# A change to a kernel

A Trainium2 kernel in Tile. Each change is traced through the code before it is run; then its result is given, and at the end why.

## The inputs

From the reference program:

~~~python
D_MODEL = 1024
BATCH = 1
SEQ = 128
DEPTH = 2
DEC_BATCH = 1
DEC_SEQ = 1024
PAST_LEN = 128
GRID_W = 64
N_EVEN = (DEPTH + 1) // 2
N_ODD = DEPTH // 2
EPS = 1e-6
H_A = 4
DH_A = D_MODEL // 8
W_A = H_A * DH_A
CHUNK_A = 128
FORGET_BIAS = 3.0
HQ_B = 8
HKV_B = 2
G_B = HQ_B // HKV_B
DH_B = D_MODEL // 16
W_B = HQ_B * DH_B
QBLOCK = 128
ROPE_THETA = 10000.0
H_C = 16
DH_C = D_MODEL // 16
W_C = H_C * DH_C
WIN_R_MAX = 8
WIN_C = 16
EVEN_SIZES = (W_A, W_A, W_A, W_A, 4 * H_A, W_B, HKV_B * DH_B, HKV_B * DH_B, W_A + W_B)
IN_EVEN = 4 * W_A + 4 * H_A + W_B + 2 * HKV_B * DH_B + W_A + W_B
IN_ODD = 4 * W_C
kernel_name = 'hybrid_mlstm_gqa_natten_diffusion_step'
_drawn_inputs = setup_inputs
def setup_inputs(seed: int = 0) -> dict:
    key = jax.random.key(seed)
    ks = jax.random.split(key, 32)
    nrm = lambda k, shape, s=1.0: s * jax.random.normal(k, shape, jnp.float32)
    gate_offset = jnp.tile(jnp.repeat(jnp.array([0.0, FORGET_BIAS], jnp.float32), H_A), 2)
    return {
        'x_prompt': nrm(ks[0], (BATCH, SEQ, D_MODEL)),
        'x_sample': nrm(ks[1], (DEC_BATCH, DEC_SEQ, D_MODEL)),
        'state_mlstm_C': nrm(ks[2], (DEC_BATCH, N_EVEN, 2, H_A, DH_A, DH_A), 0.1),
        'state_mlstm_n': nrm(ks[3], (DEC_BATCH, N_EVEN, 2, H_A, DH_A), 0.1),
        'state_mlstm_m': nrm(ks[4], (DEC_BATCH, N_EVEN, 2, H_A)),
        'cache_gqa_k': nrm(ks[5], (DEC_BATCH, N_EVEN, HKV_B, PAST_LEN, DH_B)),
        'cache_gqa_v': nrm(ks[6], (DEC_BATCH, N_EVEN, HKV_B, PAST_LEN, DH_B)),
        'cache_na_k': nrm(ks[7], (DEC_BATCH, N_ODD, H_C, PAST_LEN, DH_C)),
        'cache_na_v': nrm(ks[8], (DEC_BATCH, N_ODD, H_C, PAST_LEN, DH_C)),
        'c': nrm(ks[9], (DEC_BATCH, D_MODEL)),
        'c_ctx': nrm(ks[10], (D_MODEL,)),
        'w_mod': nrm(ks[11], (DEPTH, D_MODEL, 3 * D_MODEL), 0.5 * D_MODEL ** -0.5),
        'b_mod': nrm(ks[12], (DEPTH, 3 * D_MODEL), 0.01),
        'g_pre': 1.0 + nrm(ks[13], (DEPTH, D_MODEL), 0.05),
        'g_post': 1.0 + nrm(ks[14], (DEPTH, D_MODEL), 0.05),
        'w_in_ab': nrm(ks[15], (N_EVEN, D_MODEL, IN_EVEN), D_MODEL ** -0.5),
        'b_gates_ab': gate_offset + nrm(ks[16], (N_EVEN, 4 * H_A), 0.1),
        'g_hnorm_a': 1.0 + nrm(ks[17], (N_EVEN, W_A), 0.05),
        'g_qnorm_b': 1.0 + nrm(ks[18], (N_EVEN, DH_B), 0.05),
        'g_knorm_b': 1.0 + nrm(ks[19], (N_EVEN, DH_B), 0.05),
        'w_out_ab': nrm(ks[20], (N_EVEN, W_A + W_B, D_MODEL), (W_A + W_B) ** -0.5),
        'w_in_c': nrm(ks[21], (N_ODD, D_MODEL, IN_ODD), D_MODEL ** -0.5),
        'rpb_c': nrm(ks[22], (N_ODD, H_C, 2 * WIN_R_MAX - 1, 2 * WIN_C - 1), 0.1),
        'w_out_c': nrm(ks[23], (N_ODD, W_C, D_MODEL), W_C ** -0.5),
    }
def setup_inputs(seed=0):
    import zlib
    import numpy as np
    out = dict(_drawn_inputs(seed))
    spreads = {}
    factors = {'state_mlstm_C': 5.92,
     'state_mlstm_n': 21.922,
     'state_mlstm_m': 6.874,
     'cache_gqa_k': 8.0,
     'cache_gqa_v': 6.962,
     'g_post': 2.746,
     'g_hnorm_a': 4.561,
     'g_qnorm_b': 8.0,
     'rpb_c': 4.813}
    for name, (base, spread) in spreads.items():
        noise = np.random.default_rng([zlib.crc32(name.encode()), seed]).standard_normal(out[name].shape)
        drawn = base * np.exp(spread * noise) if base else spread * noise
        out[name] = __import__('jax').numpy.asarray(drawn.astype(out[name].dtype))
    for name, factor in factors.items():
        out[name] = (out[name] * factor).astype(out[name].dtype)
    return out
~~~

## The kernel

This version passes the check below. Parts that the changes do not touch are left out, as marked.

~~~python
from contextlib import ExitStack, contextmanager
import numpy as np
import concourse.bass as bass
import concourse.tile as tile
from concourse import mybir
from concourse._compat import with_exitstack
F32 = mybir.dt.float32
F32R = mybir.dt.float32r
AF = mybir.ActivationFunctionType
ALU = mybir.AluOpType
AX = mybir.AxisListType
PSUM = bass.MemoryType.PSUM
DRAM = bass.MemoryType.DRAM
P = 128
D = 1024
KB = D // P
T = 1152
NT = 9
NC = 3
CW = 384
HA = 4
DHB = 64
EPS = 1e-6
NEG = -1e30
NSLOT = 34
BANKS = {"pj": 2, "s": 3, "tr": 1, "ptr": 1, "o": 1}
TOKG = ((2576, 256, "kv"), (2064, 256, "q0"), (2320, 256, "q1"))
def chunk_order(d):
    return list(range(8)) if d == 0 else list(range(7, -1, -1))
class Kern:
    def __init__(self, ctx, tc, a, dbg):
        self.tc, self.nc, self.a, self.dbg = tc, tc.nc, a, dbg
        mk = lambda n, **k: ctx.enter_context(tc.tile_pool(name=n, bufs=1, **k))
        self.cp = mk("const")
        self.up = mk("slots")
        self.wp = mk("stage")
        self.sp = mk("small")
        self.dp = mk("scratch", space=DRAM)
        self.pp = mk("psum", space=PSUM)
        self.uid = 0
        self.flip = 0
        self.turn = self.turn5 = 0
    @contextmanager
    def phase(self, n, *tags):
        with self.tc.tile_pool(name=self.name(n), bufs=1, reuse_waits="tile") as tp:
            self.tp = tp
            for t in tags:
                self.t(*t)
            yield
    def name(self, n):
        self.uid += 1
        return f"{n}_{self.uid}"
    def u(self, shape, dt=F32, n="u"):
        return self.up.tile(shape, dt, tag="u", bufs=NSLOT, name=self.name(n))
    def ytile(self):
        return self.up.tile([P, T], F32, tag="y", bufs=1, name=self.name("y"))
    def st(self, shape, dt=F32, n="st"):
        return self.wp.tile(shape, dt, tag="st", bufs=3, name=self.name(n))
    def t(self, tag, bufs, shape, dt=F32):
        return self.tp.tile(shape, dt, tag=tag, bufs=bufs, name=self.name(tag))
    def sm(self, w, n="sm"):
        return self.sp.tile([P, w], F32, tag=f"sm{(w + 15) // 16}", bufs=16, name=self.name(n))
    def smg(self, w):
        return self.sp.tile([P, 4], F32, tag="smg", bufs=16, name=self.name("smg"))[:, :w]
    def const(self, shape, n, dt=F32):
        return self.cp.tile(shape, dt, tag=n, name=n)
    def ps(self, tag, dt=F32):
        return self.pp.tile([P, 512], dt, tag=tag, bufs=BANKS[tag], name=self.name(tag))
    def evac(self, out, in_):
        self.flip ^= 1
        if self.flip:
            self.nc.scalar.copy(out, in_)
        else:
            self.nc.vector.tensor_copy(out, in_)
    def flipped(self, out, in_):
        self.nc.tensor.transpose(out, in_, self.ident)
    def split(self, hi, lo, src, eng_hi=None, eng_lo=None):
        nc = self.nc
        if eng_hi is nc.vector:
            nc.vector.tensor_copy(hi, src)
        else:
            nc.scalar.copy(hi, src)
        (eng_lo or nc.gpsimd).tensor_tensor(lo, src, hi.bitcast(F32), ALU.subtract)
    def raw(self):
        return self.wp.tile([P, D], F32, tag="raw", bufs=2, name=self.name("raw"))
    def weights(self, src, vec=False, raw=None):
        nc = self.nc
        if raw is None:
            raw = self.raw()
            nc.sync.dma_start(raw, src)
        hi = self.u([P, D], F32R, "whi")
        lo = self.u([P, D], F32R, "wlo")
        self.split(hi, lo, raw, eng_hi=nc.vector if vec == "hi" else None, eng_lo=nc.vector if vec is True else None)
        return hi, lo
    def rstd(self, out, ss, n):
        nc = self.nc
        w = ss.shape[-1]
        nc.gpsimd.tensor_scalar(out, ss, 1.0 / n, EPS, ALU.mult, ALU.add)
        nc.gpsimd.tensor_tensor(out, out, self.mhalf[:, :w], ALU.pow)
    def setup(self):
# ... lines 101 to 125 left out
        self.csd = self.dp.tile([2 * KB, P], F32, name="csd")
# ... lines 127 to 132 left out
        self.x1d = self.dp.tile([T, D], F32, name="x1d")
        self.ggd = self.dp.tile([2, KB, 2, P], F32, name="ggd")
        self.rbd = self.dp.tile([2, NT, 8, P], F32, name="rbd")
        self.yd = self.dp.tile([8, P, T], F32, name="yd")
        self.gzd = self.dp.tile([4, P, T], F32, name="gzd")
    def mod_load(self, g):
        ws = []
        for q in range(4):
            wm = self.u([P, 2, 512], n="wm")
            self.nc.sync.dma_start(wm.rearrange("p a b -> p (a b)"), self.a["w_mod"][g, :, q * D : (q + 1) * D])
            ws.append(wm)
        return ws
    def mod_group(self, ws):
        nc = self.nc
        pm = self.ps("pj")
        for q, wm in enumerate(ws):
            for kk in range(2):
                k = 2 * q + kk
                b = 32 * (k % 4)
                nc.tensor.matmul(pm[b : b + 32, :], self.cT[:, k, :], wm[:, kk, :], start=k < 4, stop=k >= 4, tile_position=(0, b))
        acc = self.st([P, 512], n="acc")
        self.evac(acc, pm)
        return acc
    def mod_first(self, kind, g, ws):
        nc = self.nc
        m = (self.shift, self.scale)[kind][0]
        acc = self.mod_group(ws)
        p2 = self.ps("tr")
        for j in range(4):
            nc.tensor.matmul(p2[:, 2 * j : 2 * j + 2], acc[:, j * P : (j + 1) * P], self.sel, start=True, stop=True)
        nc.vector.tensor_copy(m[:, 4 * g : 4 * g + 4, :], p2[:, 0:8].rearrange("p (b r) -> p b r", r=2))
        self.mod_end(m, 0, kind, 4 * g, 4 * g + 4)
# ... lines 165 to 178 left out
    def mods_rest(self):
# ... lines 180 to 182 left out
        for hf in range(2):
            cb = self.t("cb", 1, [P, 2, 512])
            nc.sync.dma_start(cb.rearrange("p r (k f) -> p r k f", f=P), self.csd.rearrange("(o r k) f -> o r k f", o=1, r=2)[:, :, 4 * hf : 4 * hf + 4, :].to_broadcast([P, 2, 4, P]))
            for q in range(16):
                w = self.u([P, 2, 512], n="wm")
                nc.sync.dma_start(w.rearrange("p b k -> p (b k)"), a["w_modT"][hf, q])
                for b in range(2):
                    for r in range(2):
                        nc.vector.tensor_tensor_reduce(junk, w[:, b, :], cb[:, r, :], 1.0, 0.0, ALU.mult, ALU.add, mp[:, hf, q // 4, 2 * (q % 4) + b, r : r + 1])
                yield
        for j, (l, kind) in enumerate(((0, 2), (1, 0), (1, 1), (1, 2))):
            m = self.const([P, KB, 2], f"mod{l}{kind}")
            nc.vector.tensor_tensor(m, mp[:, 0, j], mp[:, 1, j], ALU.add)
            self.mod_end(m, l, kind)
            if kind < 2:
                (self.shift, self.scale)[kind][l] = m
    def chunk(self, n):
        return [(self.u([P, 3, CW], F32R, n + "h"), self.u([P, 3, CW], F32R, n + "l")) for _ in range(3)]
    def norm_in(self, xt, tmp, xn, eng=None):
        nc = self.nc
        ss = self.sm(1)
        nc.scalar.activation(tmp, xt, AF.Square, accum_out=ss)
        rs = self.sm(1)
        self.rstd(rs, ss, D)
        (eng or nc.vector).tensor_scalar(xn, xt, rs, 1.0, ALU.mult, ALU.mult)
    def norm_chunk(self, l, h, c, xn, ks, bank, pool=(1, 4, 6)):
        nc = self.nc
        sh, sc = self.shift[l], self.scale[l]
        for k in ks:
# ... lines 212 to 215 left out
            for r, s in ((0, slice(0, CW)),) if c < 2 else ((0, slice(0, 2 * P)), (1, slice(2 * P, CW))):
# ... lines 217 to 219 left out
                else:
                    nc.vector.tensor_scalar(full[:, s], pt[:, s], s1, s2, ALU.mult, ALU.add)
            hh, hl = self.act(h, k, c)
            self.split(hh, hl, full, eng_lo=nc.gpsimd if k in pool else nc.vector)
    def norm_out(self, l, h, i, xn, full):
        nc = self.nc
        r = 0 if i < 8 else 1
        sh, sc = self.shift[l], self.scale[l]
        for g in range(2):
            pt = self.ps(("tr", "ptr")[g])
            for j in range(4):
                k = 4 * g + j
                self.flipped(pt[:, j * P : (j + 1) * P], xn[:, k * P : (k + 1) * P])
            for j in range(4):
                k = 4 * g + j
                o, s1, s2 = pt[:, j * P : (j + 1) * P], sc[:, k, r : r + 1], sh[:, k, r : r + 1]
                if j % 2:
                    nc.scalar.activation(full[:, k, :], o, AF.Identity, scale=s1, bias=s2)
                else:
                    nc.vector.tensor_scalar(full[:, k, :], o, s1, s2, ALU.mult, ALU.add)
        o = (i % 3) * P
        for kt, (hh, hl) in enumerate(h[i // 3]):
            n = 3 if kt < 2 else 2
            f = full[:, 3 * kt : 3 * kt + n, :]
            self.split(hh[:, :n, o : o + P], hl[:, :n, o : o + P], f, eng_lo=(nc.gpsimd, nc.vector, nc.vector)[kt])
    def act(self, h, k, c, lo=0, hi=CW):
        hh, hl = h[c][k // 3]
        return hh[:, k % 3, lo:hi], hl[:, k % 3, lo:hi]
    def feat(self, h, w, evac, chunks=range(NC)):
        for c in chunks:
            ps = self.ps("pj")
            self.feat_part(ps, h, w, c, range(KB))
            evac(c, ps[:, :CW])
    def feat_part(self, ps, h, w, c, ks):
        nc = self.nc
        whi, wlo = w
        for k in ks:
            hh, hl = self.act(h, k, c)
            a, b = whi[:, k * P : (k + 1) * P], wlo[:, k * P : (k + 1) * P]
            nc.tensor.matmul(ps[:, :CW], a, hh, start=k == 0, stop=False)
            nc.tensor.matmul(ps[:, :CW], a, hl, start=False, stop=False)
            nc.tensor.matmul(ps[:, :CW], b, hh, start=False, stop=k == KB - 1)
    def tok(self, h, i, rhs, width):
        c, o = i // 3, (i % 3) * P
        return self.rows_by(lambda k: self.act(h, k, c, o, o + P), rhs, width)
    def rows_by(self, lhs, rhs, width):
        nc = self.nc
        ps = self.ps("pj")
        for k in range(KB):
            hh, hl = lhs(k)
            a, b = rhs(k)
            nc.tensor.matmul(ps[:, :width], hh, a, start=k == 0, stop=False)
            nc.tensor.matmul(ps[:, :width], hh, b, start=False, stop=False)
            nc.tensor.matmul(ps[:, :width], hl, a, start=False, stop=k == KB - 1)
        return ps[:, :width]
    def silu_gate(self, out, ps):
        nc = self.nc
        th = self.st([P, CW], n="th")
        nc.scalar.activation(th, ps, AF.Tanh, scale=0.5)
        nc.gpsimd.tensor_scalar(th, th, 0.5, 0.5, ALU.mult, ALU.add)
        nc.vector.tensor_tensor(out, th, ps, ALU.mult)
    def gates_proj(self, h):
        nc, a = self.nc, self.a
        raw = self.st([P, KB, 16], n="graw")
        nc.sync.dma_start(raw.rearrange("p a b -> p (a b)"), a["w_gate"])
        wg = self.u([P, KB, 64], F32R, "wg")
        nc.vector.memset(wg.bitcast(F32), 0.0)
        self.split(wg[:, :, 0:16], wg[:, :, 32:48], raw)
        gT = self.u([16, T], n="gT")
        def part(ps, c, ks):
            for k in ks:
                hh, hl = self.act(h, k, c)
                nc.tensor.matmul(ps[:64, :CW], wg[:, k, :], hh, start=k == 0, stop=False)
                nc.tensor.matmul(ps[:64, :CW], wg[:, k, :], hl, start=False, stop=k == KB - 1)
        def end(c, ps):
            cross = self.st([16, CW], n="cross")
            nc.scalar.copy(cross, ps[32:48, :CW])
            for o, x, y in self.rows(gT, c, ps[0:16, :CW], cross):
                nc.vector.tensor_tensor(o, x, y, ALU.add)
        return gT, part, end
    def gates(self, gT):
# ... lines 301 to 305 left out
        line = self.t("line", 1, [1, 5, 72])
# ... lines 307 to 324 left out
        for kind in range(2):
            pt = self.ps("tr")
            nc.tensor.transpose(pt[:72, :P], asm[:, kind].rearrange("p a b -> p (a b)"), self.ident)
            r = next(g72)
            nc.vector.tensor_scalar(r, pt[:72, :P], bg[:72, kind : kind + 1], None, ALU.add)
            rows.append(r)
        li, fg = rows
        lf = next(g72)
# ... lines 333 to 338 left out
        nc.vector.memset(cst, 1.0)
        nc.vector.tensor_tensor_scan(b, cst, lf, 0.0, ALU.mult, ALU.add)
        A, WK, F, M, W = (q5[:, j, :] for j in range(5))
        nc.vector.tensor_tensor(A, li, b, ALU.subtract)
# ... lines 343 to 357 left out
        for i in range(NT):
# ... lines 359 to 362 left out
            for s, order in dirs:
                c = order[i] if i < 8 else 8
                if i != 7:
                    o = minn[:, order[i + 1], s] if i < 7 else mout[:, c, s]
                    nc.vector.tensor_tensor(o, mout[:, c, s], bl[:, c, s], ALU.add)
        nc.sync.dma_start(a["out_m"], mout[:, 8, :])
        ast = line[:, 4]
        v1 = lambda t: t.rearrange("p c r -> p (c r)")
        nc.vector.tensor_tensor(ast, v1(minn), v1(amax), ALU.max)
        nc.vector.tensor_tensor(ast, v1(minn), ast, ALU.subtract)
# ... lines 373 to 384 left out
        nc.scalar.activation(W, M, AF.Exp, bias=mi[:72, 0:1], scale=-1.0)
        nc.scalar.activation(WK, A, AF.Exp, bias=mi[:72, 1:2])
        f = next(g72)
        nc.vector.tensor_tensor(f, b, M, ALU.add)
        nc.scalar.activation(F, f, AF.Exp, scale=-1.0)
        pt = self.ps("tr")
# ... lines 391 to 408 left out
    def states(self):
        nc, a = self.nc, self.a
        n0 = self.t("n0", 1, [8, P])
        nc.sync.dma_start(n0, a["n0"])
        pt = self.ps("tr")
        nc.tensor.transpose(pt[:, :8], n0, self.ident[:8, :8])
        self.n0T = self.const([P, 8], "n0T")
        nc.vector.tensor_copy(self.n0T, pt[:, :8])
    def by_cols(self, t):
        return t.rearrange("p (j r c) -> p j r c", r=16, c=8)
    def by_rows(self, t):
        return t.rearrange("p (r j c) -> p r j c", j=8, c=8)
    def rows(self, out, c, *ins):
        n = 3 if c < 2 else 2
        o = out[:, : 8 * P].rearrange("p (r j c) -> p j r c", j=8, c=8)[:, 3 * c : 3 * c + n]
        yield (o, *(self.by_cols(x[:, : n * P]) for x in ins))
        if c == 2:
            yield (out[:, 8 * P :], *(x[:, 2 * P :] for x in ins))
    def cols(self, t, ch):
        if ch == 8:
            return t[:, 8 * P :]
        return t[:, : 8 * P].rearrange("p (j r c) -> p r j c", j=8, r=16)[:, 2 * ch : 2 * ch + 2]
    def mlstm_proj(self, hd):
# ... lines 432 to 438 left out
        def tok3(src, dst):
            for g in range(NC):
                pt = self.ps("ptr")
                for i in range(3):
                    s = (3 * g + i) * P
                    self.flipped(pt[:, i * P : (i + 1) * P], src[:, s : s + P])
                self.evac(dst[:, 3 * g : 3 * g + 3, 0:P], pt[:, :CW].rearrange("p (a b) -> p a b", b=P))
        def qev(c, ps):
            for o, x in self.rows(qT, c, ps):
                self.evac(o, x)
        def kev(c, ps):
            for o, x in self.rows(kT, c, ps):
                nc.scalar.activation(o, x, AF.Copy, scale=float(P) ** -0.5)
            if c == 2:
                tok3(kT, k)
        def vev(c, ps):
            for o, x in self.rows(vT, c, ps):
                self.evac(o, x)
            if c == 2:
                nc.vector.memset(v[:, :, P], 1.0)
                tok3(vT, v)
        def oev(c, ps):
            g = gt[:, c * CW : (c + 1) * CW]
            nc.scalar.activation(g, ps, AF.Tanh, scale=0.5)
            nc.gpsimd.tensor_scalar(g, g, 1.0, self.ghn[:, hd : hd + 1], ALU.add, ALU.mult)
        def zev(c, ps):
            z = self.st([P, CW], n="z")
            self.silu_gate(z, ps)
            g = gt[:, c * CW : (c + 1) * CW]
            nc.vector.tensor_tensor(g, g, z, ALU.mult)
        return (qT, kT, k, v, gt), (qev, kev, vev, oev, zev)
    def mlstm(self, hd, qT, kT, k, v, gt):
        nc, a = self.nc, self.a
# ... lines 472 to 483 left out
        def update(chs):
            kw = self.t("kw", 2, [P, 2, P])
            for d in range(2):
                nc.gpsimd.tensor_tensor(kw[:, d, :], k[:, chs[d], :], nat[:, 1, chs[d], 4 * d + hd : 4 * d + hd + 1].to_broadcast([P, P]), ALU.mult)
            pu = self.ps("o")
            for d in range(2):
                nc.tensor.matmul(pu[:, d * P1 : (d + 1) * P1], kw[:, d, :], v[:, chs[d], :], start=True, stop=True)
            return [pu[:, d * P1 : (d + 1) * P1] for d in range(2)]
        for i in range(7):
            up = update([order[d][i] for d in range(2)])
            for d in range(2):
                ch, nx = order[d][i], order[d][i + 1]
                nc.vector.scalar_tensor_tensor(cs[d][:, nx, :], cs[d][:, ch, :], self.ast[:, ch, 4 * d + hd : 4 * d + hd + 1], up[d], ALU.mult, ALU.add)
        y = self.ytile()
        for g in range(NC):
            e = self.t("e", 3, [P, 2, CW])
            wb = self.t("e", 3, [P, 2, CW])
            for t, j in ((e, 0), (wb, 1)):
                for d in range(2):
                    src = self.rbd[j : j + 1, 3 * g : 3 * g + 3, 4 * d + hd, :]
                    nc.sync.dma_start(t[:, d, :].rearrange("p (c l) -> p c l", l=P), src.to_broadcast([P, 3, P]))
            for d in range(2):
                ev = e[:, d, :].rearrange("p (c l) -> p c l", l=P)
                av = nat[:, 0, 3 * g : 3 * g + 3, 4 * d + hd, None].to_broadcast([P, 3, P])
                nc.gpsimd.tensor_tensor(ev, av, ev, ALU.subtract)
                s = 1 if d == 0 else -1
# ... lines 510 to 512 left out
            ql = qT[:, g * CW : (g + 1) * CW]
            nc.vector.tensor_tensor(wb, wb, ql[:, None, :].to_broadcast([P, 2, CW]), ALU.mult)
            pst = self.ps("s")
            for i in range(3):
                s = (3 * g + i) * P
                nc.tensor.matmul(pst[:, i * P : (i + 1) * P], kT[:, s : s + P], qT[:, s : s + P], start=True, stop=True)
            nc.vector.tensor_tensor(e, e, pst[:, None, :CW].to_broadcast([P, 2, CW]), ALU.mult)
            po = [self.ps("s") for _ in range(2)]
            for i in range(3):
# ... lines 522 to 537 left out
            for d in range(2):
                pv = po[d][:, : 3 * P1].rearrange("p (c l) -> p c l", l=P1)
                nc.vector.tensor_tensor((hs, hb)[d], pv[:, :, 0:P], den[:, 3 * d : 3 * d + 3, None].to_broadcast([P, 3, P]), ALU.mult)
            nc.vector.tensor_tensor(hs, hs, hb, ALU.add)
            ss = self.sm(3)
            for i in range(3):
                nc.scalar.activation(hb[:, i, :], hs[:, i, :], AF.Square, accum_out=ss[:, i : i + 1])
            rs = self.sm(3)
            self.rstd(rs[:, :3], ss[:, :3], P)
            nc.gpsimd.tensor_tensor(hs, hs, rs[:, :3, None].to_broadcast([P, 3, P]), ALU.mult)
            pt = self.ps("tr")
            for i in range(3):
# ... lines 550 to 568 left out
    def gqa_tables(self):
        nc, a = self.nc, self.a
        self.rope = self.u([P, 2, NT, DHB], n="rope")
        nc.sync.dma_start(self.rope.rearrange("p a b c -> p (a b c)"), a["rope"])
        self.gqk = self.const([P, 2, DHB], "gqk")
        for j, nm in enumerate(("g_qn", "g_kn")):
            nc.sync.dma_start(self.gqk[:, j, :], a[nm].to_broadcast([P, DHB]))
        nc.vector.tensor_scalar(self.gqk[:, 0, :], self.gqk[:, 0, :], 0.125, None, ALU.mult)
    def norm_rope(self, ps, nh, j, i):
# ... lines 578 to 580 left out
        sq, x, t, t2 = (buf[:, q, :w] for q in range(4))
        hv = lambda x: x.rearrange("p (h d) -> p h d", d=DHB)
        nc.scalar.activation(sq, ps, AF.Square)
        nc.vector.tensor_tensor(hv(x), hv(ps), self.gqk[:, j, None, :].to_broadcast([P, nh, DHB]), ALU.mult)
        ss = self.sm(nh)
        nc.vector.reduce_sum(ss[:, :nh], hv(sq), axis=AX.X)
        rs = self.sm(nh)
        self.rstd(rs[:, :nh], ss[:, :nh], DHB)
        nc.vector.tensor_tensor(hv(t), hv(x), self.rope[:, 0, i, None, :].to_broadcast([P, nh, DHB]), ALU.mult)
        v5 = lambda x: x.rearrange("p (h x y z) -> p h x y z", x=2, y=2, z=16)
        sn = self.rope[:, 1, i, :].rearrange("p (x y z) -> p x y z", x=2, y=2)
        for hf in range(2):
            nc.vector.tensor_tensor(v5(t2)[:, :, :, hf, :], v5(x)[:, :, :, 1 - hf, :], sn[:, None, :, hf, :].to_broadcast([P, nh, 2, 16]), ALU.mult)
        nc.gpsimd.tensor_tensor(t, t, t2, ALU.add)
        nc.gpsimd.tensor_tensor(hv(t), hv(t), rs[:, :nh, None].to_broadcast([P, nh, DHB]), ALU.mult)
        return hv(t)
    def gqa_weights(self, g):
        a = self.a
        return [self.weights(a["w_tok"][g, :, q * D : (q + 1) * D], True) for q in range(2)]
    def key_stack(self, k, cols, bufs):
        nc = self.nc
        kd = self.t("kd", bufs, [P, 4, 2, DHB], F32R)
        hi = kd[:, 0:2, 0, :]
        nc.scalar.copy(hi, k)
        nc.gpsimd.tensor_tensor(kd[:, 2, :, :], k, hi.bitcast(F32), ALU.subtract)
        nc.vector.tensor_copy(kd[:, 0:2, 1, :], hi.bitcast(F32))
        pt = self.ps("ptr", F32R)
        for j in range(3):
            nc.tensor.transpose(pt[:, j * P : (j + 1) * P], kd[:, j].rearrange("p a b -> p (a b)"), self.identr)
        cols(pt[:, : 3 * P].bitcast(F32))
    def gqa_kv(self, h, w):
        nc, a = self.nc, self.a
        rhs = lambda k: tuple(x[:, (k % 4) * 256 : (k % 4 + 1) * 256] for x in w[k // 4])
        self.Kst = [self.u([P, T], F32R, n="Kst") for _ in range(3)]
        self.KstP = self.const([P, 3, P], "KstP", F32R)
# ... lines 616 to 631 left out
            def put(pt):
                if i == 8:
                    self.evac(self.KstP.rearrange("p a b -> p (a b)"), pt)
                else:
                    s = (8 if i == NT else i) * P
                    for j in range(3):
                        self.evac(self.Kst[j][:, s : s + P], pt[:, j * P : (j + 1) * P])
            self.key_stack(k, put, 3)
        return ahead
    def gqa_q(self, h, g, w, Qs, early):
        nc = self.nc
        ahead = None
        rhs = lambda k: tuple(x[:, (k % 4) * 256 : (k % 4 + 1) * 256] for x in w[k // 4])
        Q = []
        for i in range(NT):
            if i == NT - 4:
                ahead = self.gqa_weights(2) if g == 0 else self.gqa_gate(0)
            if i >= NT - 2 and g:
                q0 = Qs[0][0][:, i - NT + 2]
                early.append(self.gqa_scores([q0[:, hh] for hh in range(2)], 0, lambda s: self.u(s, n="pr")))
            ps = self.tok(h, i, rhs, 256)
            q = self.norm_rope(ps, 4, 0, i)
# ... lines 654 to 659 left out
            if i % 2 == 0:
                Q.append(self.u([P, 2, 4, P], F32R, n="Q"))
            self.evac(Q[-1][:, i % 2].rearrange("p a b -> p (a b)"), pt.bitcast(F32))
        return Q, ahead
    def zb(self, h):
        nc, a = self.nc, self.a
        for j in range(4):
            gz = self.u([P, T], n="gz")
            w = self.weights(a["w_ab"][20 + j], True)
            if j == 3:
                ahead = self.gqa_weights(0)
            self.feat(h, w, lambda c, ps: self.silu_gate(gz[:, c * CW : (c + 1) * CW], ps))
            nc.sync.dma_start(self.gzd[j], gz)
        return ahead
    def gqa_terms(self, q, kv, K, o=slice(None)):
        b = slice(kv * DHB, (kv + 1) * DHB)
        return (q, K[kv][:, o]), (q[b], K[2][b, o])
    def gqa_scores(self, Q, kv, new):
        nc = self.nc
        prs = []
        zero = self.zero[:, 0:1].to_broadcast([P, CW])
        for hh in range(2):
            pr = new([P, NC, CW])
            m3 = self.smg(3)
            for c in range(NC):
                s = self.ps(['s', 's', 's'][self.turn5 % 3])
                self.turn5 += 1
                for part, (x, y) in enumerate(self.gqa_terms(Q[hh], kv, self.Kst, slice(c * CW, (c + 1) * CW))):
                    nc.tensor.matmul(s[:, :CW], x, y, start=part == 0, stop=part == 1)
                nc.vector.tensor_tensor_reduce(pr[:, c, :], s[:, :CW], zero, -1.0, -NEG, ALU.add, ALU.min, m3[:, c : c + 1])
            nm = self.smg(1)
            nc.vector.tensor_reduce(nm, m3, AX.X, ALU.min)
# ... lines 692 to 694 left out
            for c in range(NC):
                nc.gpsimd.tensor_scalar(pr[:, c, :], pr[:, c, :], r, 1.0, ALU.mult, ALU.mult)
            prs.append(pr)
        return prs
    def gqa_apply(self, prs, V, po):
        nc = self.nc
        for c in range(NC):
            pts = []
            for hh in range(2):
# ... lines 704 to 710 left out
                else:
                    nc.scalar.copy(pt, tr[:, :CW])
                pts.append(pt)
            for m in range(3):
                kt = 3 * c + m
# ... lines 716 to 718 left out
    def gqa_gate(self, j):
        gz = self.u([P, T], n="gz")
        self.nc.sync.dma_start(gz, self.gzd[j])
        return gz
    def gqa_pair(self, Q, j, between, early, gz):
        nc = self.nc
        kv = j // 2
        V = lambda t: t[..., kv * DHB : (kv + 1) * DHB]
        y = self.ytile()
        for c in range(NC):
            po = self.ps("o")
            for t in range(3):
                i = 3 * c + t
                q = [Q[kv][i // 2][:, i % 2, 2 * (j % 2) + hh, :] for hh in range(2)]
                o = po[:, t * P : (t + 1) * P]
                if i < 8:
                    prs = early.pop(0) if early else self.gqa_scores(q, kv, lambda s: self.t("pr", 4, s))
                    self.gqa_apply(prs, V(self.V), o)
                    next(between, None)
                else:
                    self.ctx_unit([self.gqa_terms(x, kv, [self.KstP[:, j] for j in range(3)]) for x in q], [V(self.VP)] * 2, o, ("pt", 4, [P, CW]))
            self.put_y(4 + j, c, po, gz, y)
        return y
    def put_y(self, k, c, po, gz, y):
        nc = self.nc
        o = slice(c * CW, (c + 1) * CW)
        nc.vector.tensor_tensor(y[:, o], po[:, :CW], gz[:, o], ALU.mult)
        if k < KB - 1:
            nc.sync.dma_start(self.yd[k, :, o], y[:, o])
    def ctx_unit(self, S, V, po, tmp):
        nc = self.nc
        pr = self.t(*tmp)[:, : 2 * P].rearrange("p (h k) -> p h k", h=2)
        nm, s = self.sm(2), []
        for hh in range(2):
            s.append(self.ps("s")[:, :P])
            for part, (x, y) in enumerate(S[hh]):
                nc.tensor.matmul(s[hh], x, y, start=part == 0, stop=part == 1)
            nc.vector.reduce_max(nm[:, hh : hh + 1], s[hh], axis=AX.X, negate=True)
        r = self.sm(2)
        for hh in range(2):
            nc.scalar.activation(pr[:, hh, :], s[hh], AF.Exp, bias=nm[:, hh : hh + 1], accum_out=r[:, hh : hh + 1])
        nc.vector.reciprocal(r[:, :2], r[:, :2])
        nc.gpsimd.tensor_tensor(pr, pr, r[:, :2, None].to_broadcast([P, 2, P]), ALU.mult)
        tr = self.ps("tr")
        for hh in range(2):
            self.flipped(tr[:, hh * P : (hh + 1) * P], pr[:, hh, :])
        pt = self.t(*tmp)[:, : 2 * P]
        self.evac(pt, tr[:, : 2 * P])
        for hh in range(2):
            b = hh * DHB
            nc.tensor.matmul(po[b : b + DHB, :], V[hh], pt[:, hh * P : (hh + 1) * P], start=True, stop=True, tile_position=(0, b))
    def load_y(self, i, last=None, now=True):
        nc = self.nc
        n = KB - (last is not None)
        o = slice(i * P, (i + 1) * P)
        y = self.wp.tile([P, KB, P], F32, tag="raw", bufs=2, name=self.name("y"))
        nc.sync.dma_start(y[:, :n], self.yd[:n, :, o].rearrange("k p t -> p k t"))
        hi = self.u([P, KB, P], F32R, "yh")
        lo = self.u([P, KB, P], F32R, "yl")
        self.split(hi[:, :n], lo[:, :n], y[:, :n], eng_lo=(nc.gpsimd, nc.vector)[i % 2])
        if n < KB:
            self.late_y = lambda: self.split(hi[:, n], lo[:, n], last[:, o], nc.vector, nc.vector)
            if now:
                self.late_y()
        return hi, lo
    def w_out(self, l, j):
        return self.weights(self.a["w_out"][l, j], j % 2)
    def out_half(self, y, w, n, o, ss):
        nc = self.nc
        part = lambda x, k: x[:, (k % 2) * 512 : (k % 2 + 1) * 512]
        ps = self.rows_by(lambda k: (y[0][:, k], y[1][:, k]), lambda k: tuple(part(x, k) for x in w[4 * n + k // 2]), 512)
        oh = o[:, n * 512 : (n + 1) * 512]
        nc.scalar.activation(oh, ps, AF.Square, accum_out=ss[:, n : n + 1])
        nc.vector.tensor_copy(oh, ps)
    def out_end(self, o, ss, xt, out_ap):
        nc = self.nc
        rs = self.sm(1)
        nc.vector.tensor_tensor(rs, ss[:, 0:1], ss[:, 1:2], ALU.add)
        self.rstd(rs, rs, D)
        nc.vector.scalar_tensor_tensor(o, o, rs, self.gg, ALU.mult, ALU.mult)
        nc.vector.tensor_tensor(xt, xt, o, ALU.add)
        nc.sync.dma_start(out_ap, xt)
    def load_gg(self, l, r, gg):
        nc = self.nc
        self.gg = gg
        nc.sync.dma_start(self.gg, self.ggd[l : l + 1, :, r, :].to_broadcast([P, KB, P]))
        self.gg = self.gg.rearrange("p k f -> p (k f)")
    def na_proj(self, h, p):
        nc, a = self.nc, self.a
        W = lambda b: self.weights(a["w_c"][4 * p + b])
        two = lambda t: t[2 * p : 2 * p + 2].rearrange("h t d -> t h d")
        v2 = lambda t: t.rearrange("p (h d) -> p h d", d=DHB)
        vc = self.t("vc", 2, [P, P])
        nc.sync.dma_start(v2(vc), two(a["nv"]))
        kc = self.st([P, 2, DHB], n="kc")
        nc.sync.dma_start(kc, two(a["nk"]))
        kx = self.t("kx", 2, [P, 3, P], F32R)
        self.key_stack(kc, lambda pt: self.evac(kx.rearrange("p a b -> p (a b)"), pt), 1)
        gz = self.u([P, T], n="gz")
        zev = lambda c, ps: self.silu_gate(gz[:, c * CW : (c + 1) * CW], ps)
        if p < 7:
            self.feat(h, W(3), zev)
        v = self.u([P, NT, P], n="v")
        def vev(c, ps):
            vT = self.st([P, CW], n="vT")
            self.evac(vT, ps)
            pt = self.ps("ptr")
            for i in range(3):
                self.flipped(pt[:, i * P : (i + 1) * P], vT[:, i * P : (i + 1) * P])
            nc.vector.tensor_copy(v[:, 3 * c : 3 * c + 3, :].rearrange("p a b -> p (a b)"), pt[:, :CW])
        q = [self.u([P, T], F32R, n="q") for _ in range(2)]
        def qev(c, ps):
            o = slice(c * CW, (c + 1) * CW)
            for hh in range(2):
                b = hh * DHB
                hi, lo = q[hh][b : b + DHB, o], q[hh][DHB - b : 2 * DHB - b, o]
                nc.scalar.activation(hi, ps[b : b + DHB], AF.Copy, scale=0.125)
                nc.vector.scalar_tensor_tensor(lo, ps[b : b + DHB], 0.125, hi.bitcast(F32), ALU.mult, ALU.subtract)
        k = [self.u([P, T], F32R, n="k") for _ in range(2)]
        kl = self.u([P, T], F32R, n="kl")
        kp = self.st([P, P], n="kp")
        def kev(c, ps):
            o = slice(c * CW, (c + 1) * CW)
            for hh in range(2):
                b = slice(hh * DHB, hh * DHB + DHB)
                r = slice(DHB - hh * DHB, 2 * DHB - hh * DHB)
                nc.scalar.copy(k[hh][b, o], ps[b])
                nc.vector.tensor_tensor(kl[b, o], ps[b], k[hh][b, o].bitcast(F32), ALU.subtract)
                nc.sync.dma_start(k[hh][r, o].bitcast(F32), k[hh][b, o].bitcast(F32))
            if c == 2:
                nc.vector.tensor_copy(kp, ps[:, 256:])
                tr = self.ps("ptr")
                self.flipped(tr[:, :P], kp)
                ko = self.st([P, P], n="ko")
                nc.vector.tensor_copy(ko, tr[:, :P])
                nc.sync.dma_start(two(a["out_nk"]), v2(ko))
        self.feat(h, W(2), vev)
        nc.sync.dma_start(two(a["out_nv"]), v2(v[:, 8, :]))
        late = []
        if p < 7:
            self.feat(h, W(0), qev)
            self.feat(h, W(1), kev)
        else:
            self.feat(h, W(1), kev)
            wq, wz = W(0), W(3)
            late = [lambda w=w, e=e, c=c: self.feat(h, w, e, [c]) for c in range(NC) for w, e in ((wq, qev), (wz, zev))]
        def terms(hh, j, j0, j1):
            b = slice(hh * DHB, hh * DHB + DHB)
            qs, ks = slice(j * P, (j + 1) * P), slice(j0 * P, (j1 + 1) * P)
            return (q[hh][:, qs], k[hh][:, ks]), (q[hh][b, qs], kl[b, ks])
        return (q, terms, v, gz, kx, vc), late
    def na_pair(self, p, q, terms, v, gz, kx, vc):
        nc, a = self.nc, self.a
        bias = []
        for hh in range(2):
            b = self.u([P, T], n="bias")
            nc.sync.dma_start(b, a["na_bias"][2 * p + hh])
            bias.append(b)
        y = self.ytile()
        for c in range(NC):
            po = self.ps("o")
            for t in range(3):
                if t:
                    yield y
                j = 3 * c + t
                o = po[:, t * P : (t + 1) * P]
                if j < 8:
                    self.na_unit(q, terms, v, kx, vc, bias, j, o, p == 7)
                else:
                    self.ctx_unit([terms(hh, 8, 8, 8) for hh in range(2)], [v[:, 8, 0:DHB], v[:, 8, DHB:]], o, ("pt", 4, [P, 512]))
            self.put_y(p, c, po, gz, y)
            yield y
    def na_unit(self, q, terms, v, kx, vc, bias, j, po, alone):
        nc = self.nc
        j0, j1 = max(j - 1, 0), min(j + 1, 7)
        nl = (j1 - j0 + 1) * P
        n = nl + P
        lo, co, bo = (0, nl, 0) if j == 0 else (P, 0, 256 if j < 7 else 768)
        pts = []
        for hh in range(2):
            qs = q[hh][:, j * P : (j + 1) * P]
            s = self.ps("s")
# ... lines 901 to 906 left out
            nm = self.sm(1)
            nc.vector.tensor_tensor_reduce(x, s[:, :n], bias[hh][:, bo : bo + n], -1.0, -NEG, ALU.add, ALU.min, nm)
            r = self.sm(1)
            nc.scalar.activation(x, x, AF.Exp, bias=nm, scale=-1.0, accum_out=r)
# ... lines 911 to 916 left out
            self.evac(pt[:, :n], tr[:, :n])
            pts.append(pt)
        nk = n // P
        for i in range(nk):
# ... lines 921 to 924 left out
    def run(self):
        nc, a = self.nc, self.a
        x = lambda i: a["x_sample"][i * P : (i + 1) * P, :] if i < 8 else a["x_prompt"]
        W = lambda hd, b: self.weights(a["w_ab"][5 * hd + b])
        with self.phase("front"):
            self.setup()
            xs = []
            def load(i):
                xt = self.raw() if i in (4, 5) else self.u([P, D], n="x")
                nc.sync.dma_start(xt, x(i))
                xs.append(xt)
            def scale(i):
                self.norm_in(xs[i], self.t("x", 3, [P, D]), xs[i], nc.gpsimd if 3 <= i < 6 else None)
            def norm(c, ks, *banks):
                self.norm_chunk(0, h, c, xs[3 * c : 3 * c + 3], ks, lambda k: banks[k % len(banks)], (1, 4, 6) if c else (6,))
            for kind in range(2):
                (self.shift, self.scale)[kind][0] = self.const([P, KB, 2], f"mod0{kind}")
# ... lines 942 to 950 left out
            pr, evs = self.mlstm_proj(0)
            w = [W(0, 0), self.weights(a["w_ab"][1], "hi")]
            wm = [self.mod_load(g) for g in (1, 3)]
            raw = self.u([P, D], n="raw")
            nc.sync.dma_start(raw, a["w_ab"][2])
            norm(0, range(4), "ptr", "s", "s", "s")
            w.append(self.weights(None, raw=raw))
            acc = [self.ps("o")] + [self.ps("s") for _ in range(3)]
            part = [gpart] + [lambda ps, c, ks, w=w: self.feat_part(ps, h, w, c, ks) for w in w]
            for b in range(4):
                part[b](acc[b], 0, range(4))
# ... lines 962 to 971 left out
            for c in range(NC):
                for b in range(4):
                    ps = self.ps("pj") if c else acc[b]
                    part[b](ps, c, range(0 if c else 4, KB))
                    (evs[b - 1] if b else gend)(c, ps[:, :CW])
                    if c == 1 and b == 0:
                        norm(2, range(KB), "tr", "ptr")
        rest = iter(())
        def blocks(hd, evs, bs):
            for b in bs:
                w = W(hd, b)
                for c in range(NC):
                    self.feat(h, w, evs[b], [c])
                    next(rest, None)
        with self.phase("a"):
            self.gates(gT)
            self.states()
            blocks(0, evs, (3, 4))
            nxt, evs = self.mlstm_proj(1)
            blocks(1, evs, (0, 1))
        with self.phase("mlstm", ("c0", 1, [P, 2, P]), ("e", 3, [P, 2, CW])):
            rest = self.mods_rest()
            for hd in range(HA):
                self.mlstm(hd, *pr)
                if hd < HA - 1:
                    pr = nxt
                    blocks(hd + 1, evs, (2, 3, 4))
                    if hd < HA - 2:
                        nxt, evs = self.mlstm_proj(hd + 2)
                        blocks(hd + 2, evs, (0, 1))
            for _ in rest:
                pass
            self.gqa_tables()
        with self.phase("g", ("nr", 3, [P, 4, 256]), ("kd", 3, [P, 2, 2, 2, DHB], F32R)):
            w = self.gqa_kv(h, self.zb(h))
            Q, early = [], []
            for g in range(2):
                q, w = self.gqa_q(h, g, w, Q, early)
                Q.append(q)
        gz, w = w, []
        with self.phase("gqa"):
            ahead = (w.append(self.w_out(0, k)) for k in range(KB))
            for j in range(4):
                last = self.gqa_pair(Q, j, ahead if j >= 2 else iter(()), early, gz)
                gz = self.gqa_gate(j + 1) if j < 3 else None
        h = []
        with self.phase("out0"):
            new = lambda: self.t("x", 5, [P, D])
            ys = [self.load_y(i, last) for i in range(2)]
            for c in range(NC):
                tiles = range(3 * c, 3 * c + 3)
                if c < 2:
                    h.append(self.chunk("h"))
                else:
                    os = [(new(), self.sm(2)) for _ in tiles]
                    for i in tiles:
                        if i + 2 < NT:
                            ys.append(self.load_y(i + 2, last))
                        self.out_half(ys[i], w, 0, *os[i % 3])
                    h.append(self.chunk("h"))
                for i in tiles:
                    if i in (0, 8):
                        self.load_gg(0, i // 8, self.t("gg", 1, [P, KB, P]))
                    if c < 2:
                        ys.append(self.load_y(i + 2, last))
                    xt = new()
                    nc.sync.dma_start(xt, x(i))
                    o, ss = (new(), self.sm(2)) if c < 2 else os[i % 3]
                    for n in range(c // 2, 2):
                        self.out_half(ys[i], w, n, o, ss)
                    self.out_end(o, ss, xt, self.x1d[i * P : (i + 1) * P, :])
                    self.norm_in(xt, o, o)
                    self.norm_out(1, h, i, o, xt.rearrange("p (k t) -> p k t", t=P))
        with self.phase("na"):
            for p in range(8):
                tiles, late = self.na_proj(h, p)
                unit = self.na_pair(p, *tiles)
                if p < 7:
                    for _ in unit:
                        pass
            w, ys = [], []
            def out(i):
                if i in (0, 8):
                    self.load_gg(1, i // 8, self.u([P, KB, P], n="gg"))
                if i + 1 < NT:
                    ys.append(self.load_y(i + 1, last))
                xt = self.u([P, D], n="x")
                nc.sync.dma_start(xt, self.x1d[i * P : (i + 1) * P, :])
                o, ss = self.u([P, D], n="o"), self.sm(2)
                for n in range(2):
                    self.out_half(ys[i], w, n, o, ss)
                self.out_end(o, ss, xt, a["out_ys"][i * P : (i + 1) * P, :] if i < 8 else a["out_yp"])
            late[0]()
            late[1]()
            for j, last in enumerate(unit):
                for f in late[2 * j + 2 : 2 * j + 4]:
                    f()
                for k in range(3 * j, min(3 * j + 3, KB)):
                    w.append(self.w_out(1, k))
                if j == 0:
                    ys = [self.load_y(0, last, False)]
                if j == 2:
                    self.late_y()
                if j in (4, 6):
                    out(j // 2 - 2)
            for i in range(2, NT):
                out(i)
@with_exitstack
def tile_kernel(ctx: ExitStack, tc: tile.TileContext, dbg=None, **a):
    Kern(ctx, tc, a, dbg).run()
def _by_cols(t):
    return np.ascontiguousarray(t.reshape(16, 8, 8, -1).transpose(1, 0, 2, 3)).reshape(t.shape)
def _by_rows(t):
    return np.ascontiguousarray(t.reshape(8, 16, 8, -1).transpose(1, 0, 2, 3)).reshape(t.shape)
def _rope_tables():
    f32 = np.float32
    t = _by_cols(np.arange(1024))
    row, col = (t // 64).astype(f32), (t % 64).astype(f32)
    q = DHB // 4
    freqs = (f32(10000.0) ** (-np.arange(q, dtype=f32) / f32(q))).astype(f32)
    ar, ac = row[:, None] * freqs, col[:, None] * freqs
    cos = np.concatenate([np.cos(ar), np.cos(ar), np.cos(ac), np.cos(ac)], 1)
    sin = np.concatenate([-np.sin(ar), np.sin(ar), -np.sin(ac), np.sin(ac)], 1)
    cos = np.concatenate([cos, np.ones((P, DHB))], 0)
    sin = np.concatenate([sin, np.zeros((P, DHB))], 0)
    tab = np.stack([cos, sin]).astype(f32).reshape(2, NT, P, DHB)
    return np.ascontiguousarray(tab.transpose(2, 0, 1, 3).reshape(P, 2 * NT * DHB))
def _consts():
    c = np.zeros((P, 258), np.float32)
    c[:, :P] = np.eye(P)
    c[:, P : 2 * P] = np.eye(P)[::-1]
    for p in range(P):
        if p % 32 < 2:
            c[p, 2 * P + p % 32] = 1.0
    return c
def _bias_index():
    WR, WC, R, G = 8, 16, 16, 64
    def part(j, j0, j1):
        q = np.arange(P)
        qr, qc = q // 8, 8 * j + q % 8
        kk = np.arange((j1 - j0 + 1) * P)
        kr, kc = (kk % P) // 8, 8 * (j0 + kk // P) + kk % 8
        rs = np.clip(qr - WR // 2, 0, R - WR)[:, None]
        cs = np.clip(qc - WC // 2, 0, G - WC)[:, None]
        ok = (kr >= rs) & (kr < rs + WR) & (kc >= cs) & (kc < cs + WC)
        ix = (kr[None] - qr[:, None] + WR - 1) * (2 * WC - 1) + kc[None] - qc[:, None] + WC - 1
        return np.where(ok, ix, -1)
    zero = np.full((P, P), -2)
    return np.concatenate([part(0, 0, 1), zero, part(3, 2, 4), zero, part(7, 6, 7)], 1)
def _blocks(w, cols, width=P):
    return np.stack([w[:, c : c + width].reshape(KB, P, width).transpose(1, 0, 2).reshape(P, KB * width) for c in cols])
def layout(i):
# ... lines 1124 to 1135 left out
    a["b_gates"] = np.tile(g["b_gates_ab"].reshape(2, 2, 4).transpose(0, 2, 1).reshape(8, 2), (NT, 1))
# ... lines 1137 to 1146 left out
    a["w_out"] = wo.transpose(0, 4, 1, 3, 2, 5).reshape(2, KB, P, D)
    a["w_c"] = _blocks(g["w_in_c"][0], [b * D + p * P for p in range(8) for b in range(4)])
    ix = _bias_index()
    rpb = g["rpb_c"][0].reshape(16, -1)
# ... lines 1151 to 1154 left out
OUTS = {
# ... lines 1156 to 1165 left out
SHAPES = [(1, P, D), (1, 1024, D), (1, 1, 2, 4, P, P), (1, 1, 2, 4, P), (1, 1, 2, 4), (1, 1, 2, P, DHB), (1, 1, 2, P, DHB), (1, 1, 16, P, DHB), (1, 1, 16, P, DHB)]
def finish(o):
    o = [np.asarray(x) for x in o]
    o[1] = _by_rows(o[1])
    return tuple(x.reshape(s) for x, s in zip(o, SHAPES))
def kernel(**inputs):
# ... lines 1172 to 1175 left out
    for n, v in layout(inputs).items():
        arrays[f"in_{n}_dram"] = v
        args[n] = nc.dram_tensor(f"in_{n}_dram", v.shape, F32, kind="ExternalInput").ap()
    for i, (n, shape) in enumerate(OUTS.items()):
        args[n] = nc.dram_tensor(f"out_{i}_dram", shape, F32, kind="ExternalOutput").ap()
# ... lines 1181 to 1185 left out
~~~

## The check

Each version is built for the chip and then run in the instruction-level simulator with its race detector on. The run must end, and the outputs must be finite and agree with the reference within bounds. A version can fail by a data race, a semaphore race, a deadlock, NaN or inf, wrong values, a read of memory that it has not written, or a refusal by the build. The simulator fills memory that was never written with NaN and refuses most reads of bytes that still belong to an earlier tile. Tile gives a tile its slot at its first write; tiles of one tag take their slots in the order in which the code first writes them, while other ready work may be reordered; a deadlock over slots is found when the kernel is built.

## Change 1, to the kernel above

~~~diff
--- before.py
+++ after.py
@@ -783,29 +783,30 @@
         return hi, lo
     def w_out(self, l, j):
         return self.weights(self.a["w_out"][l, j], j % 2)
-    def out_half(self, y, w, n, o, ss):
+    def out_half(self, y, w, n, o, ss, gg):
         nc = self.nc
         part = lambda x, k: x[:, (k % 2) * 512 : (k % 2 + 1) * 512]
         ps = self.rows_by(lambda k: (y[0][:, k], y[1][:, k]), lambda k: tuple(part(x, k) for x in w[4 * n + k // 2]), 512)
         oh = o[:, n * 512 : (n + 1) * 512]
         nc.scalar.activation(oh, ps, AF.Square, accum_out=ss[:, n : n + 1])
-        nc.vector.tensor_copy(oh, ps)
+        nc.vector.tensor_tensor(oh, ps, gg[:, n * 512 : (n + 1) * 512], ALU.mult)
     def out_end(self, o, ss, xt, out_ap):
         nc = self.nc
         rs = self.sm(1)
         nc.vector.tensor_tensor(rs, ss[:, 0:1], ss[:, 1:2], ALU.add)
         self.rstd(rs, rs, D)
-        nc.vector.scalar_tensor_tensor(o, o, rs, self.gg, ALU.mult, ALU.mult)
-        nc.vector.tensor_tensor(xt, xt, o, ALU.add)
+        nc.vector.scalar_tensor_tensor(xt, o, rs, xt, ALU.mult, ALU.add)
         nc.sync.dma_start(out_ap, xt)
     def load_gg(self, l, r, gg):
-        nc = self.nc
-        self.gg = gg
-        nc.sync.dma_start(self.gg, self.ggd[l : l + 1, :, r, :].to_broadcast([P, KB, P]))
-        self.gg = self.gg.rearrange("p k f -> p (k f)")
-    def na_proj(self, h, p):
+        self.nc.sync.dma_start(gg.rearrange("p (k f) -> p k f", f=P), self.ggd[l : l + 1, :, r, :].to_broadcast([P, KB, P]))
+        return gg
+    def na_weights(self, p, b, raw=None):
+        if raw is not None:
+            self.nc.sync.dma_start(raw, self.a["w_c"][4 * p + b])
+        return self.weights(self.a["w_c"][4 * p + b], raw=raw)
+    def na_proj(self, h, p, w):
         nc, a = self.nc, self.a
-        W = lambda b: self.weights(a["w_c"][4 * p + b])
+        W = lambda b: self.na_weights(p, b)
         two = lambda t: t[2 * p : 2 * p + 2].rearrange("h t d -> t h d")
         v2 = lambda t: t.rearrange("p (h d) -> p h d", d=DHB)
         vc = self.t("vc", 2, [P, P])
@@ -817,7 +818,7 @@
         gz = self.u([P, T], n="gz")
         zev = lambda c, ps: self.silu_gate(gz[:, c * CW : (c + 1) * CW], ps)
         if p < 7:
-            self.feat(h, W(3), zev)
+            self.feat(h, w[0] or W(3), zev)
         v = self.u([P, NT, P], n="v")
         def vev(c, ps):
             vT = self.st([P, CW], n="vT")
@@ -852,7 +853,7 @@
                 ko = self.st([P, P], n="ko")
                 nc.vector.tensor_copy(ko, tr[:, :P])
                 nc.sync.dma_start(two(a["out_nk"]), v2(ko))
-        self.feat(h, W(2), vev)
+        self.feat(h, w[1] or W(2), vev)
         nc.sync.dma_start(two(a["out_nv"]), v2(v[:, 8, :]))
         late = []
         if p < 7:
@@ -1014,6 +1015,7 @@
             for j in range(4):
                 last = self.gqa_pair(Q, j, ahead if j >= 2 else iter(()), early, gz)
                 gz = self.gqa_gate(j + 1) if j < 3 else None
+        gg = [self.load_gg(0, 0, self.raw())]
         h = []
         with self.phase("out0"):
             new = lambda: self.t("x", 5, [P, D])
@@ -1024,42 +1026,43 @@
                     h.append(self.chunk("h"))
                 else:
                     os = [(new(), self.sm(2)) for _ in tiles]
+                    gg.append(self.load_gg(0, 1, self.raw()))
                     for i in tiles:
                         if i + 2 < NT:
                             ys.append(self.load_y(i + 2, last))
-                        self.out_half(ys[i], w, 0, *os[i % 3])
+                        self.out_half(ys[i], w, 0, *os[i % 3], gg[i // 8])
+                    first = [self.na_weights(0, 3, new())]
                     h.append(self.chunk("h"))
                 for i in tiles:
-                    if i in (0, 8):
-                        self.load_gg(0, i // 8, self.t("gg", 1, [P, KB, P]))
                     if c < 2:
                         ys.append(self.load_y(i + 2, last))
                     xt = new()
                     nc.sync.dma_start(xt, x(i))
                     o, ss = (new(), self.sm(2)) if c < 2 else os[i % 3]
                     for n in range(c // 2, 2):
-                        self.out_half(ys[i], w, n, o, ss)
+                        self.out_half(ys[i], w, n, o, ss, gg[i // 8])
                     self.out_end(o, ss, xt, self.x1d[i * P : (i + 1) * P, :])
                     self.norm_in(xt, o, o)
                     self.norm_out(1, h, i, o, xt.rearrange("p (k t) -> p k t", t=P))
+        first.append(self.na_weights(0, 2))
         with self.phase("na"):
             for p in range(8):
-                tiles, late = self.na_proj(h, p)
+                tiles, late = self.na_proj(h, p, (None, None) if p else first)
                 unit = self.na_pair(p, *tiles)
                 if p < 7:
                     for _ in unit:
                         pass
-            w, ys = [], []
+            w, ys, gg = [], [], []
             def out(i):
-                if i in (0, 8):
-                    self.load_gg(1, i // 8, self.u([P, KB, P], n="gg"))
+                if i in (0, 6):
+                    gg.append(self.load_gg(1, i // 6, self.u([P, D], n="gg")))
                 if i + 1 < NT:
                     ys.append(self.load_y(i + 1, last))
                 xt = self.u([P, D], n="x")
                 nc.sync.dma_start(xt, self.x1d[i * P : (i + 1) * P, :])
                 o, ss = self.u([P, D], n="o"), self.sm(2)
                 for n in range(2):
-                    self.out_half(ys[i], w, n, o, ss)
+                    self.out_half(ys[i], w, n, o, ss, gg[i // 8])
                 self.out_end(o, ss, xt, a["out_ys"][i * P : (i + 1) * P, :] if i < 8 else a["out_yp"])
             late[0]()
             late[1]()
~~~

### Trace

1. Hunks, in order.
- `out_half`: takes `gg`; the PSUM copy becomes `tensor_tensor(oh, ps, gg[...], ALU.mult)`; tag "pj", half n of a [P, 1024] tile.
- `out_end`: two vector operations become one, `scalar_tensor_tensor(xt, o, rs, xt, mult, add)`.
- `load_gg`: writes a [P, 1024] tile through a (k f) view and returns it; `self.gg` goes.
- `na_weights`: new; optional `raw` filled by a DMA of `w_c[4p+b]`.
- `na_proj`: takes `w`; blocks 3 and 2 may come preloaded.
- Before "out0": `gg = [self.load_gg(0, 0, self.raw())]`, tag "raw" (bufs=2).
- c == 2: `gg.append(self.load_gg(0, 1, self.raw()))`, the same tag; then `first = [self.na_weights(0, 3, new())]`, tags "x" (5) and "u" (34).
- The phase tag "gg" is removed.
- After the phase: `first.append(self.na_weights(0, 2))`, tags "raw" and "u".
- "na": `gg` is a list, loaded at i = 0 and 6 into "u" tiles.

2. Arithmetic of `out_half` and `out_end`. The sum of squares still comes from `ps`, through `activation(oh, ps, AF.Square, accum_out=...)`, before `oh` is overwritten by ps·gg. Then xt = (ps·gg)·rs + xt, where it was xt + (ps·rs)·gg. These agree up to rounding. The new `tensor_tensor` has one PSUM input and one SBUF input; the Trainium skill's PSUM page allows VectorE one tensor input from PSUM, so it is legal. `xt` as input and output of one operation has the identical pattern, element on element, and has the full 128 partitions.

3. Shape of `load_gg`. `ggd[l : l + 1, :, r, :]` is [1, 8, 128], broadcast to [128, 8, 128]. The destination is `gg.rearrange("p (k f) -> p k f", f=P)` on 1024 columns, so k = 8. Element k·128+f is the feature order that `out_half` slices with n·512. The view fits both `self.raw()` ([P, D]) and the `u([P, D])` tile.

4. Index of `gg`. In "out0" the uses are `gg[i // 8]`: 0 for i = 0..7, 1 for i = 8. At c == 2 the list already has two entries. In "na", `if i in (0, 6)` loads with r = i // 6, giving 0 and then 1; i = 6 and 7 still read `gg[0]`, and i = 8 reads `gg[1]`. No index is out of range, and the values are those of the old code.

5. Question: do two slots of "raw" suffice in "out0"? Its users are `raw()` and `load_y`, whose `y` is `self.wp.tile([P, KB, P], F32, tag="raw", bufs=2, ...)`. Both are 4 KiB per partition, in the same pool `self.wp`. Order of first writes from the new line on: gg0, y0, y1 (from `ys = [self.load_y(i, last) for i in range(2)]`), then y2 to y4 in c = 0, y5 to y7 in c = 1 (`load_y(i + 2)` for i = 3, 4, 5).
gg0 holds one slot throughout. Each y is released once its `split` has run, so y0..y7 can pass one after another through the other slot. The splits need "u" slots, which the early trips supply as before. Up to i = 5 this is slower, but it moves.

6. c = 2. Code order: `os` is formed, three "x" handles with no write yet. Then `gg.append(self.load_gg(0, 1, self.raw()))` writes gg1 by DMA: it takes the slot that y7 leaves. Slots now: gg0, gg1. Next, i = 6: `if i + 2 < NT` is 8 < 9, so `load_y(8, last)` runs and y8 wants a third "raw" slot. For i = 7 and 8 there is no load. So y8 must wait for gg0 or gg1 to be released.

7. Who reads gg0 last? `gg[i // 8]` with i = 6, 7 in the first loop (n = 0), and again in the second loop: `for n in range(c // 2, 2)` is n = 1, so `out_half(ys[6], w, 1, ...)` and `out_half(ys[7], w, 1, ...)` both read `gg[0][:, 512:1024]`. The release of gg0 therefore follows i = 7, n = 1. gg1 is read by i = 8 at n = 0 and n = 1, so its release follows i = 8, n = 1.

8. Can the scheduler run i = 6 and 7, n = 1 before y8 arrives? `rows_by` takes `self.ps("pj")`, with 2 banks. The first writes of that tag in c = 2 come in this order: (6, n=0), (7, n=0), (8, n=0), (6, n=1), (7, n=1), (8, n=1). The tag's tiles are first written in code order, so (6, n=1) may not take its bank before (8, n=0) has. The first write of (8, n=0) is `nc.tensor.matmul(ps[:, :width], hh, a, start=k == 0, ...)` at k = 0, with `hh = ys[8][0][:, 0]`. That is `hi`, written by `self.split(hi[:, :n], lo[:, :n], y[:, :n], ...)` from y8, which `dma_start(y[:, :n], self.yd[...])` fills.

9. The circle: y8's DMA needs a "raw" slot; gg0 gives its slot up only after (7, n=1); (7, n=1) gets its "pj" tile only after the first write of (8, n=0); (8, n=0) needs ys[8], hence y8. The other exit, gg1, needs (8, n=0) itself. Could y8 be first written before gg1? Both carry the tag "raw", and gg1's DMA stands before the inner loop, so code order fixes gg1 first. Could gg1 wait instead? Then y8, behind it in the tag, waits too. No path leads out.

10. Contrast with the version before: `load_gg` wrote a tile of its own phase tag, `self.t("gg", 1, ...)`, and at i = 8 that tile waited only for earlier `out_end` reads. In "out0", "raw" then carried nothing but short-lived staging tiles, so both slots always came back.

11. Remaining places. "u" count at c = 2: w 16, chunks 12, ys of 6, 7 and 8 another 6, in all 34. The two tiles for `first` and the six of the last chunk need 8, which w[0..3] return after the n = 0 reads. That closes exactly.

12. "x" count: o6, o7, o8, the weight staging tile and one xt make 5. The staging tile is released after its split, which waits only for those "u" slots. No second cycle arises here. The staging tile is filled in `na_weights` before `weights(..., raw=raw)` splits it.

13. `first[0]` is block 3 and `first[1]` is block 2, matching `w[0] or W(3)` and `w[1] or W(2)`; for p > 0 both are None. The tuples are truthy, so no array truth test occurs. `first.append(self.na_weights(0, 2))` takes a "raw" tile after gg0 and gg1 have had their last readers, in code order. `na_unit` and `mods_rest` are partly left out; nothing in this finding rests on them.

14. Weighing. The arithmetic, shapes and indices hold. The slot cycle among gg0, gg1 and y8 in the two-slot tag "raw" does not depend on timing: two long-lived tiles hold both slots while a third, needed by (8, n=0), stands ahead of their last readers. The forecast is that the build's slot allocation finds a deadlock before anything is simulated.

Verdict before the run: it deadlocks (chance of passing: 4 in 100).

### Result

The version deadlocked.

~~~text
DeadlockException: Deadlock detected!
Tile y_1894_9663 (needed by I-9664, InstDMACopy from kernel.py::775) is waiting for a slot of tag 'raw' of pool 'stage' (bufs=2); all of that tag's slots are held by raw_1789_9010, raw_1893_9661.
If the tiles on a line above must be live at the same time, raise bufs= for their tag or give some of them another tag.
  line 1184, in kernel: with tile.TileContext(nc, schedule_with_timeline_sim=True) as tc:
~~~

## Trying a fix

Step 9 found it: `y_1894` is y8, and the holders `raw_1789` and `raw_1893` are gg0 and gg1, filling `bufs=2` of tag `raw`. A repair must let y8 take its slot before gg1; moving one line does that without adding a buffer.

~~~diff
--- before.py
+++ after.py
@@ -1027,8 +1027,8 @@
                 else:
                     os = [(new(), self.sm(2)) for _ in tiles]
-                    gg.append(self.load_gg(0, 1, self.raw()))
                     for i in tiles:
                         if i + 2 < NT:
                             ys.append(self.load_y(i + 2, last))
+                            gg.append(self.load_gg(0, 1, self.raw()))
                         self.out_half(ys[i], w, 0, *os[i % 3], gg[i // 8])
                     first = [self.na_weights(0, 3, new())]
~~~

With c == 2 the condition holds only for i = 6, so gg1 is loaded once, still ahead of its first reader, i = 8. It takes the slot y8 leaves after its split, while gg0 keeps the other. No storage is added. The risk is a hidden second fault: "u" closes exactly at 34 and "x" at 5, and the preloaded weights stay alive into "na". Both counts still release in order, so passing is likely. Chance of passing: 85 in 100.

The patched version passed the check.

The pass confirms that y8 before gg1 breaks the slot cycle and that the later slot counts close; the patched version was not run on a chip. The patch cures the fault for the check and keeps the whole change. It only moves gg1's load behind y8's, so that load now waits for y8's split. "A repair must let y8 take its slot before gg1" is too strong: giving gg1 another tag would also break the cycle.

## Why change 1 failed

The rule is that a tile that waits for a slot needs at least one holder of that tag's slots that can be released without it. With `bufs=2` on "raw" and first writes in code order, in "raw" and in "pj", y8 had none. One holder may depend on the waiting tile: in the patched version gg0's last reader still depends on y8, which takes the other slot. Before the change, `self.t("gg", 1, [P, KB, P])` kept these tiles under a tag of their own, so only short-lived staging tiles used "raw" in this phase.

On a chip. The build stops while the instructions are being ordered, so no program exists and nothing reaches a chip.

The trace in hindsight. Steps 6 to 9 decided it, and they hold: both slots taken, y8 third, and the "pj" order that keeps gg0 alive. The patched version keeps the `first` preload, the multiplication inside `out_half` and the i // 6 index, and its pass shows no further fault in them for this check. No step of the finding rested on left-out lines.

To carry over. When a long-lived tile moves into a small tag shared with staging tiles, list the tag's first writes in code order and, for each later one, check that at least one slot holder can be released without it; count a dependence through the first-write order of another tag, such as a PSUM one, as well.
